# A change to a kernel

A Trainium2 kernel in Tile. Each change is traced through the code before it is run; then its result is given, and at the end why.

## The inputs

From the reference program:

~~~python
D_MODEL = 2048
BATCH = 1
SEQ = 256
DEPTH = 1
PLE_DIM = 256
D_FF = ((8 * D_MODEL // 3 + 255) // 256) * 256
MIX_WIDTH = D_MODEL
GDN_HEAD_DIM = 128
GDN_WIDTH = MIX_WIDTH // 2
GDN_HEADS = GDN_WIDTH // GDN_HEAD_DIM
SSM_HEAD_DIM = 64
SSM_WIDTH = MIX_WIDTH - GDN_WIDTH
SSM_HEADS = SSM_WIDTH // SSM_HEAD_DIM
SSM_GROUPS = 2
SSM_STATE = 128
CONV_K = 4
CHUNK = 64
EPS = 1e-6
GDN_QKV_DIM = 3 * GDN_WIDTH
SSM_XBC_DIM = SSM_WIDTH + 2 * SSM_GROUPS * SSM_STATE
IN_SIZES = (GDN_QKV_DIM, GDN_WIDTH, GDN_HEADS, GDN_HEADS, SSM_WIDTH, SSM_XBC_DIM, SSM_HEADS)
IN_DIM = sum(IN_SIZES)
IN_SPLITS = tuple(int(s) for s in np.cumsum(IN_SIZES)[:-1])
kernel_name = 'hybrid_gdn_ssd_macaron_block'
~~~

The reference program's inputs, by name, type and shape:

~~~text
x: float32 [1, 256, 2048]
p: float32 [1, 1, 256, 256]
ffn1_norm: float32 [1, 2048]
ffn1_w_gate: float32 [1, 2048, 5632]
ffn1_w_up: float32 [1, 2048, 5632]
ffn1_w_down: float32 [1, 5632, 2048]
mix_norm: float32 [1, 2048]
w_in: float32 [1, 2048, 6688]
gdn_conv_w: float32 [1, 4, 3072]
gdn_a_log: float32 [1, 8]
gdn_dt_bias: float32 [1, 8]
gdn_out_norm: float32 [1, 128]
ssm_conv_w: float32 [1, 4, 1536]
ssm_conv_b: float32 [1, 1536]
ssm_a_log: float32 [1, 16]
ssm_dt_bias: float32 [1, 16]
ssm_d: float32 [1, 16]
ssm_out_norm: float32 [1, 1024]
w_out: float32 [1, 2048, 2048]
ffn2_norm: float32 [1, 2048]
ffn2_w_gate: float32 [1, 2048, 5632]
ffn2_w_up: float32 [1, 2048, 5632]
ffn2_w_down: float32 [1, 5632, 2048]
ple_norm: float32 [1, 2048]
ple_w_gate: float32 [1, 2048, 2048]
ple_w_proj: float32 [1, 256, 2048]
ple_post_norm: float32 [1, 2048]
final_norm: float32 [2048]
~~~

## The kernel

This version passes the check below.

~~~python
from contextlib import ExitStack
import numpy as np
import concourse.bass as bass
import concourse.tile as tile
from concourse import mybir
from concourse._compat import with_exitstack
F32 = mybir.dt.float32
F32R = mybir.dt.float32r
AF = mybir.ActivationFunctionType
ALU = mybir.AluOpType
PSUM = bass.MemoryType.PSUM
P = 128
PIECE = 1024
T = 256
D = 2048
KD = D // P
F = 5632
NF = F // P
HF = NF // 2
QF = HF // 2
GH = 8
SH = 16
EPS = 1e-6
BIG = -1e30
PARAMS = [
    ("ffn1", 16), ("mix", 16), ("ffn2", 16), ("ple", 16), ("post", 16), ("final", 16),
    ("gconv", 96), ("sconv", 48), ("sbias", 12), ("snorm", 8), ("gnorm", 1), ("sd", 8),
    ("alog", 24), ("dtb", 24),
]
POFF = {}
_o = 0
for _n, _c in PARAMS:
    POFF[_n] = (_o, _c)
    _o += _c
NPAR = _o
BS = 16
LEVELS = [16, 32, 64]
WAIT = 9
WARM = 10
AHEAD = 0
NCON = P * (3 + len(LEVELS))
PER = BS * P + BS
NSC = 4 * (P // BS) * PER
def constant_pack():
    i = np.arange(P)
    r, c = i[:, None], i[None, :]
    parts = [r == c, r <= c, np.where(r <= c, 0.0, BIG)]
    for s in LEVELS:
        parts.append((r // (2 * s) == c // (2 * s)) & ((r // s) % 2 == 1) & ((c // s) % 2 == 0))
    return np.concatenate([np.asarray(a, np.float32) for a in parts], axis=1)
@with_exitstack
def tile_hybrid_block(ctx, tc, xT, pT, con, par, wgu1, wd1, wnar, win, wout, wgu2, wd2, wproj, wple, outT):
    nc = tc.nc
    act, dve, pool, pe = nc.scalar, nc.vector, nc.gpsimd, nc.tensor
    cp = ctx.enter_context(tc.tile_pool(name="cp", bufs=1))
    rawp = ctx.enter_context(tc.tile_pool(name="rawp", bufs=3))
    hip = ctx.enter_context(tc.tile_pool(name="hip", bufs=4))
    lop = ctx.enter_context(tc.tile_pool(name="lop", bufs=4))
    small = ctx.enter_context(tc.tile_pool(name="small", bufs=2))
    tp = ctx.enter_context(tc.tile_pool(name="tp", bufs=2))
    psm = ctx.enter_context(tc.tile_pool(name="psm", bufs=4, space=PSUM))
    psx = ctx.enter_context(tc.tile_pool(name="psx", bufs=4, space=PSUM))
    hT = cp.tile([P, KD, T], F32, name="hT")
    xs = cp.tile([P, KD, 2, T], F32R, name="xs")
    part = cp.tile([P, NPAR], F32, name="part")
    cont = cp.tile([P, NCON], F32, name="cont")
    ones = cp.tile([P, P], F32, name="ones")
    pool.memset(ones, 1.0)
    ident, upper, cmask = (cont[:, i * P:(i + 1) * P] for i in range(3))
    lmask = {s: cont[:, (3 + i) * P:(4 + i) * P] for i, s in enumerate(LEVELS)}
    def pv(name):
        o, c = POFF[name]
        return part[:, o:o + c]
    def over(ap, n):
        return ap.unsqueeze(1).to_broadcast([ap.shape[0], n, ap.shape[-1]])
    def mm_bank(name):
        return psm.tile([P, 2, T], F32, tag="mm", name=name)
    def mx_bank(name):
        return psx.tile([P, 512], F32, tag="mx", name=name)
    def load(src):
        raw = rawp.tile([P, 2048], F32, tag="raw", name="raw")
        nc.sync.dma_start(raw[:, :src.shape[-1]], src)
        return raw
    def split(src):
        n = src.shape[-1]
        hi = hip.tile([P, PIECE], F32R, tag="hi", name="hi")[:, :n]
        lo = lop.tile([P, PIECE], F32R, tag="lo", name="lo")[:, :n]
        act.copy(hi, src)
        dve.tensor_tensor(out=lo, in0=src, in1=hi.bitcast(F32), op=ALU.subtract)
        return hi.rearrange("p (k m) -> p k m", m=P), lo.rearrange("p (k m) -> p k m", m=P)
    def chain(ps, hi, lo, act_in, ks, first=True, last=True):
        for i, (w, k) in enumerate(ks):
            start, stop = first and i == 0, last and i == len(ks) - 1
            if not start:
                pe.matmul(ps[:, 0, :], lo[:, w, :], act_in[:, k, 0, :], start=False, stop=False,
                          skip_group_check=True)
            pe.matmul(ps, hi[:, w, :], act_in[:, k], start=start, stop=stop, skip_group_check=True)
            if start:
                pe.matmul(ps[:, 0, :], lo[:, w, :], act_in[:, k, 0, :], start=False, stop=False,
                          skip_group_check=True)
    def single(src, act_in, ks):
        ps = mm_bank("mm")
        raw = load(src)
        n = len(ks)
        step = PIECE // P
        for w in range(0, n, step):
            hi, lo = split(raw[:, w * P:(w + step) * P])
            for i in range(step):
                k = ks[w + i]
                pe.matmul(ps[:, 0, :], hi[:, i, :], act_in[:, k, 0, :], start=k == ks[0], stop=False)
                pe.matmul(ps[:, 0, :], hi[:, i, :], act_in[:, k, 1, :], start=False, stop=False)
                pe.matmul(ps[:, 0, :], lo[:, i, :], act_in[:, k, 0, :], start=False, stop=k == ks[-1])
            tick()
        return ps[:, 0, :]
    def product(srcs, act_in, ks, out):
        ps = mm_bank("mm")
        done, total = 0, len(ks)
        step = PIECE // P
        for src in srcs:
            raw = load(src)
            n = total // len(srcs)
            for w in range(0, n, step):
                m = min(step, n - w)
                hi, lo = split(raw[:, w * P:(w + m) * P])
                chain(ps, hi, lo, act_in, [(i, ks[done + i]) for i in range(m)], done == 0, done + m == total)
                done += m
                tick()
        total_of(ps, out)
    def total_of(ps, out):
        act.copy(out, ps[:, 0, :])
        dve.tensor_tensor(out=out, in0=out, in1=ps[:, 1, :], op=ALU.add)
    side = []
    def tick():
        for g in list(side):
            with tc.high_priority(offset=AHEAD):
                if next(g, g) is g:
                    side.remove(g)
    def drain(gens):
        while any(g in side for g in gens):
            tick()
    full = list(range(KD))
    def split_x(k, wname):
        w = pv(wname)[:, k:k + 1]
        act.activation(xs[:, k, 0, :], hT[:, k, :], AF.Copy, scale=w)
        dve.scalar_tensor_tensor(out=xs[:, k, 1, :], in0=hT[:, k, :], scalar=w, in1=xs[:, k, 0, :].bitcast(F32),
                                 op0=ALU.mult, op1=ALU.subtract)
    def split_into(dst, src):
        act.copy(dst[:, :, 0, :], src)
        dve.tensor_tensor(out=dst[:, :, 1, :], in0=src, in1=dst[:, :, 0, :].bitcast(F32), op=ALU.subtract)
    def sumsq(acc, src, first):
        if first:
            act.activation(acc, src, AF.Square)
            return
        sq = tp.tile([P, 2, T], F32, tag="sq", name="sq", bufs=1)
        act.activation(sq, src, AF.Square)
        pool.tensor_tensor(out=acc, in0=acc, in1=sq, op=ALU.add)
    def rsq(m, n, name):
        y = small.tile([P, n], F32, tag=f"rsq{n}", name=name)
        pool.tensor_tensor(out=y, in0=m, in1=mhalf[:, :n], op=ALU.pow)
        t = small.tile([P, n], F32, tag=f"rsqt{n}", name=name + "t")
        dve.tensor_tensor(out=t, in0=y, in1=y, op=ALU.mult)
        dve.scalar_tensor_tensor(out=t, in0=t, scalar=-0.5, in1=m, op0=ALU.mult, op1=ALU.mult)
        dve.scalar_tensor_tensor(out=y, in0=t, scalar=1.5, in1=y, op0=ALU.add, op1=ALU.mult)
        return y
    mhalf = cp.tile([P, 16], F32, name="mhalf")
    pool.memset(mhalf, -0.5)
    def stats(squares, width, name, use, wait=2):
        for _ in range(wait):
            yield
        m = small.tile([P, 2], F32, tag="rm", name=name + "m")
        banks = [mx_bank(f"{name}{c}") for c in range(2)]
        for i, sq in enumerate(squares):
            for c, ps in enumerate(banks):
                pe.matmul(ps[:, 0:1], sq[:, c * P:(c + 1) * P], ones[:, 0:1], start=i == 0,
                          stop=i == len(squares) - 1)
        for c, ps in enumerate(banks):
            dve.tensor_scalar(m[:, c:c + 1], ps[:, 0:1], 1.0 / width, EPS, op0=ALU.mult, op1=ALU.add)
        y = rsq(m, 2, name)
        if wait:
            yield
        ps = mx_bank(name + "row")
        for c in range(2):
            pe.matmul(ps[:, c * P:(c + 1) * P], y[:, c:c + 1].to_broadcast([P, P]), ident, start=True, stop=True)
        use(ps[:, :T])
    def begin(gen):
        side.append(gen)
        return gen
    def fold(acc):
        pool.tensor_tensor(out=acc[:, 0, :], in0=acc[:, 0, :], in1=acc[:, 1, :], op=ALU.add)
        return [acc[:, 0, :]]
    def new_acc():
        return tp.tile([P, 2, T], F32, tag="acc", name="acc")
    warm = small.tile([P, 1], F32, tag="warm", name="warm", bufs=1)
    act.activation(warm, ones[:, 0:1], AF.Silu)
    ps = mx_bank("warm")
    for i in range(WARM):
        pe.matmul(ps[:, 0:P], ones, ones, start=i == 0, stop=i == WARM - 1)
    dve.tensor_copy(warm, ps[:, 0:1])
    def first_tiles(outs):
        begun = ExitStack()
        start_pool = begun.enter_context(tc.tile_pool(name="start", bufs=3))
        first = [start_pool.tile([P, 2048], F32, tag="raw", name="first") for _ in range(3)]
        nc.sync.dma_start(part, par)
        for k in range(0, KD, 4):
            s = slice(k * P, (k + 4) * P)
            if k == 0:
                nc.sync.dma_start(hT[:, 0:2, :], xT[:, 0:2, :])
                nc.sync.dma_start(first[0][:, s], wgu1[0, 0, :, s])
                nc.sync.dma_start(hT[:, 2:4, :], xT[:, 2:4, :])
            else:
                nc.sync.dma_start(hT[:, k:k + 4, :], xT[:, k:k + 4, :])
                nc.sync.dma_start(first[0][:, s], wgu1[0, 0, :, s])
            nc.sync.dma_start(first[1][:, s], wgu1[0, 1, :, s])
            nc.sync.dma_start(first[2][:, s], wgu1[1, 0, :, s])
        nc.sync.dma_start(cont[:, :P], con[:, :P])
        banks = [mm_bank("mm") for _ in outs]
        for k in range(0, KD, 4):
            for i in range(k, k + 4):
                split_x(i, "ffn1")
            for ps, raw in zip(banks, first):
                hi, lo = split(raw[:, k * P:(k + 4) * P])
                chain(ps, hi, lo, xs, [(i, k + i) for i in range(4)], k == 0, k == KD - 4)
        for ps, out in zip(banks, outs):
            total_of(ps, out)
        begun.close()
    def ffn(wgu, wd, squares, next_name, start=None):
        with tc.tile_pool(name="hid", bufs=1) as hp, tc.tile_pool(name="ft", bufs=2) as ft:
            hid = hp.tile([P, HF, 2, T], F32R, name="hid")
            r = hp.tile([P, T], F32, name="r")
            rh = hp.tile([P, T], F32, name="rh")
            new = new_acc()
            def use(row):
                dve.tensor_copy(r, row)
                act.mul(rh, row, 0.5)
            gen = None
            for half in range(2):
                for f in range(0, HF, 2):
                    t = ft.tile([P, 2, T], F32, tag="t", name="t")
                    s = ft.tile([P, 2, T], F32, tag="s", name="s")
                    tiles = [(wgu[half * HF + f + j, b], out[:, j, :]) for j in range(2) for b, out in ((0, t), (1, s))]
                    if start is not None:
                        start([out for _, out in tiles[:3]])
                        tiles = tiles[3:]
                        start = None
                    for n, (w, out) in enumerate(tiles):
                        if gen is None and n == len(tiles) - 2 or len(tiles) == 1:
                            gen = begin(stats(squares(), D, "ffn", use))
                        product([w], xs, full, out)
                    drain([gen])
                    dve.tensor_tensor(out=t, in0=t, in1=over(r, 2), op=ALU.mult)
                    act.activation(t, t, AF.Silu)
                    dve.tensor_tensor(out=s, in0=s, in1=t, op=ALU.mult)
                    split_into(hid[:, f:f + 2], s)
                for o in range(0, KD, 2):
                    t = ft.tile([P, 2, T], F32, tag="t", name="t")
                    for j in range(2):
                        product([wd[half, o + j, q] for q in range(2)], hid, list(range(HF)), t[:, j, :])
                    dve.tensor_tensor(out=t, in0=t, in1=over(rh, 2), op=ALU.mult)
                    dve.tensor_tensor(out=hT[:, o:o + 2, :], in0=hT[:, o:o + 2, :], in1=t, op=ALU.add)
                    if half == 1:
                        split_x(o, next_name)
                        split_x(o + 1, next_name)
                        sumsq(new, hT[:, o:o + 2, :], o == 0)
        return new
    def token_squares():
        acc = new_acc()
        for k in range(0, KD, 2):
            sumsq(acc, hT[:, k:k + 2, :], k == 0)
        return fold(acc)
    zero = tp.tile([P, 4, P], F32, tag="acc", name="zero")
    pool.memset(zero, 0.0)
    blocks = [[tc.dram_tile([NSC], F32, name=f"blk{n}{i}") for n in "lxy"] for i in range(2)]
    def whole(t):
        return t.rearrange("(m x) -> m x", x=NSC // 4)[:, 0:P * P].rearrange("m (p f) -> p m f", f=P)
    def diagonal(t):
        return t.rearrange("(b x) -> b x", x=PER)[:, :BS * P].rearrange("b (i s) -> b i s", s=P)[:, :, 0:BS]
    acc = ffn(wgu1, wd1, token_squares, "mix", first_tiles)
    nc.sync.dma_start(cont[:, P:], con[:, P:])
    for bl in blocks:
        for t in bl[1:]:
            nc.sync.dma_start(whole(t), zero)
    with ExitStack() as mix:
        mp = mix.enter_context(tc.tile_pool(name="mp", bufs=1))
        m2 = mix.enter_context(tc.tile_pool(name="m2", bufs=2))
        oT = mp.tile([P, GH, T], F32, name="oT")
        yT = mp.tile([P, 8, T], F32, name="yT")
        r = mp.tile([P, T], F32, name="r")
        gcw = mp.tile([P, 24, 4], F32, name="gcw")
        dve.tensor_scalar(gcw, pv("gconv").rearrange("p (t k) -> p t k", k=4), 0.5, None, op0=ALU.mult)
        scw = mp.tile([P, 12, 4], F32, name="scw")
        dve.tensor_scalar(scw, pv("sconv").rearrange("p (t k) -> p t k", k=4), 0.5, None, op0=ALU.mult)
        hgn = mp.tile([P, 1], F32, name="hgn")
        dve.tensor_scalar(hgn, pv("gnorm"), 0.5, None, op0=ALU.mult)
        scb = mp.tile([P, 12], F32, name="scb")
        dve.tensor_scalar(scb, pv("sbias"), 0.5, None, op0=ALU.mult)
        def project(w0, out):
            for j in range(2):
                product([win[w0 + j]], xs, full, out[:, j, :])
        cin = mp.tile([P, 2, T + 3], F32, name="cin")
        pool.memset(cin[:, :, 0:3], 0.0)
        gen = begin(stats(fold(acc), D, "mix", lambda row: dve.tensor_copy(r, row)))
        project(0, cin[:, :, 3:])
        front = [0]
        drain([gen])
        raw = load(wnar)
        ps = mm_bank("nar")
        for k in range(0, KD, 8):
            nhi = hip.tile([P, PIECE], F32R, tag="hi", name="hi").rearrange("p (k m) -> p k m", m=P)
            nlo = lop.tile([P, PIECE], F32R, tag="lo", name="lo").rearrange("p (k m) -> p k m", m=P)
            pool.memset(nhi[:, :, 32:].bitcast(F32), 0.0)
            pool.memset(nlo[:, :, 32:].bitcast(F32), 0.0)
            rv = raw[:, k * 32:(k + 8) * 32].rearrange("p (k m) -> p k m", m=32)
            act.copy(nhi[:, :, 0:32], rv)
            dve.tensor_tensor(out=nlo[:, :, 0:32], in0=rv, in1=nhi[:, :, 0:32].bitcast(F32), op=ALU.subtract)
            chain(ps, nhi, nlo, xs, [(i, k + i) for i in range(8)], k == 0, k == 8)
        sT = tp.tile([P, 2, T], F32, tag="sq", name="sT", bufs=1)[0:32, 0, :]
        dve.tensor_tensor(out=sT, in0=ps[0:32, 0, :], in1=r[0:32, :], op=ALU.mult)
        sT1 = m2.tile([32, T], F32, tag="gct", name="sT1", bufs=1)
        dve.tensor_tensor(out=sT1, in0=ps[0:32, 1, :], in1=r[0:32, :], op=ALU.mult)
        dve.tensor_tensor(out=sT, in0=sT, in1=sT1, op=ALU.add)
        sc = mp.tile([P, 2, 32], F32, name="sc")
        sp = mp.tile([P, 2, 24], F32, name="sp")
        s1 = mp.tile([P, 2, 24], F32, name="s1")
        s2 = mp.tile([P, 2, 24], F32, name="s2")
        s3 = mp.tile([P, 2, 24], F32, name="s3")
        dt = sp[:, :, 8:24]
        ea = mp.tile([P, 24], F32, name="ea")
        gl = mp.tile([P, 2, 32], F32, name="gl")
        beta = mp.tile([P, 2, GH], F32, name="beta")
        gc = mp.tile([P, 2, 24], F32, name="gc")
        dte = mp.tile([P, 24], F32, name="dte")
        ngc = mp.tile([P, 2, 24], F32, name="ngc")
        gct = m2.tile([64, P], F32, tag="gct", name="gct", bufs=1)
        rows = tc.dram_tile([2, 32, P], F32, name="rows")
        egc = mp.tile([P, GH], F32, name="egc")
        negc = mp.tile([P, GH], F32, name="negc")
        def scalars():
            yield
            ps = mx_bank("scp")
            for c in range(2):
                pe.transpose(ps[:, c * 32:(c + 1) * 32], sT[:, c * P:(c + 1) * P], ident[0:32, 0:32])
            dve.tensor_copy(sc, ps[:, 0:64].rearrange("p (c n) -> p c n", c=2))
            dve.tensor_tensor(out=sp, in0=sc[:, :, 0:24], in1=over(pv("dtb"), 2), op=ALU.add)
            dve.scalar_tensor_tensor(out=s1, in0=sp, scalar=-1.0, in1=sp, op0=ALU.mult, op1=ALU.max)
            act.activation(s1, s1, AF.Exp, scale=-1.0)
            dve.tensor_scalar(s2, s1, 2.0, None, op0=ALU.add)
            dve.reciprocal(s2, s2)
            dve.tensor_tensor(out=s1, in0=s1, in1=s2, op=ALU.mult)
            dve.tensor_tensor(out=s2, in0=s1, in1=s1, op=ALU.mult)
            dve.tensor_scalar(s3, s2, 2.0 / 17, None, op0=ALU.mult)
            for n in (15, 13, 11, 9, 7, 5, 3):
                dve.scalar_tensor_tensor(out=s3, in0=s3, scalar=2.0 / n, in1=s2, op0=ALU.add, op1=ALU.mult)
            dve.scalar_tensor_tensor(out=s3, in0=s3, scalar=2.0, in1=s1, op0=ALU.add, op1=ALU.mult)
            dve.scalar_tensor_tensor(out=sp, in0=sp, scalar=0.0, in1=s3, op0=ALU.max, op1=ALU.add)
            act.activation(ea, pv("alog"), AF.Exp)
            pool.memset(gl[:, :, 24:32], 0.0)
            dve.scalar_tensor_tensor(out=gl[:, :, 0:24], in0=sp, scalar=-1.0, in1=over(ea, 2), op0=ALU.mult, op1=ALU.mult)
            act.activation(beta, sc[:, :, 24:32], AF.Exp, scale=-1.0)
            dve.tensor_scalar(beta, beta, 1.0, None, op0=ALU.add)
            dve.reciprocal(beta, beta)
            for _ in range(3):
                yield
            ps = mx_bank("gcp")
            pe.matmul(ps[:, 0:64], upper, gl.rearrange("p c n -> p (c n)"), start=True, stop=True)
            pe.matmul(ps[:, 64:88], ones, gl[:, 0, 0:24], start=True, stop=True)
            dve.tensor_copy(gc, ps[:, 0:64].rearrange("p (c n) -> p c n", c=2)[:, :, 0:24])
            dve.tensor_tensor(out=dte, in0=ps[:, 64:88], in1=gc[:, 0, :], op=ALU.subtract)
            act.activation(dte, dte, AF.Exp)
            dve.tensor_scalar(ngc, gc, -1.0, None, op0=ALU.mult)
            ps = mx_bank("gct")
            pe.matmul(ps[0:64, 0:P], gl.rearrange("p c n -> p (c n)"), upper, start=True, stop=True)
            dve.tensor_copy(gct, ps[0:64, 0:P])
            nc.gpsimd.dma_start(rows.rearrange("c n i -> (c n) i"), gct)
            act.activation(egc, gc[:, 1, 0:GH], AF.Exp)
            dve.tensor_scalar(negc, egc, -1.0, None, op0=ALU.mult)
        scalars_done = begin(scalars())
        def conv_silu(w0, cw, cb, outs):
            if w0 not in front:
                project(w0, cin[:, :, 3:])
            dve.tensor_tensor(out=cin[:, :, 3:], in0=cin[:, :, 3:], in1=over(r, 2), op=ALU.mult)
            u = m2.tile([P, 2, T], F32, tag="u", name="u", bufs=1)
            for j in range(2):
                if cb is None:
                    act.activation(u[:, j, :], cin[:, j, 0:T], AF.Copy, scale=cw[:, j, 0:1])
                else:
                    act.activation(u[:, j, :], cin[:, j, 0:T], AF.Identity, bias=cb[:, j:j + 1],
                                   scale=cw[:, j, 0:1])
                for k in range(1, 4):
                    dve.scalar_tensor_tensor(out=u[:, j, :], in0=cin[:, j, k:k + T], scalar=cw[:, j, k:k + 1],
                                             in1=u[:, j, :], op0=ALU.mult, op1=ALU.add)
            th = m2.tile([P, 2, T], F32, tag="th", name="th", bufs=1)
            act.activation(th, u, AF.Tanh)
            dve.scalar_tensor_tensor(out=outs, in0=th, scalar=1.0, in1=u, op0=ALU.add, op1=ALU.mult)
        def silu_gate(w0):
            t = m2.tile([P, 2, T], F32, tag="u", name="zt", bufs=1)
            th = m2.tile([P, 2, T], F32, tag="th", name="zth", bufs=1)
            project(w0, t)
            dve.tensor_tensor(out=t, in0=t, in1=over(r, 2), op=ALU.mult)
            act.activation(th, t, AF.Tanh, scale=0.5)
            dve.scalar_tensor_tensor(out=t, in0=th, scalar=1.0, in1=t, op0=ALU.add, op1=ALU.mult)
            return t
        def spread(src):
            d = m2.tile([P, 4, P], F32, tag="dec", name="dec")
            nc.gpsimd.dma_start(d.rearrange("p (c n) i -> p c n i", c=src.shape[0]),
                                src.unsqueeze(0).to_broadcast([P, *src.shape]))
            return d
        def decay(d, c):
            pool.tensor_tensor(out=d, in0=d, in1=over(cmask, 4), op=ALU.add)
            for m in range(4):
                act.activation(d[:, m, :], d[:, m, :], AF.Exp, bias=c[m])
        NB = 4 * (P // BS)
        def gdn_pair(i, KQ, V):
            h0 = 2 * i
            mats = [(c, hh) for c in range(2) for hh in range(2)]
            tok = [slice(c * P, (c + 1) * P) for c in range(2)]
            d = spread(rows[:, h0:h0 + 2, :])
            yield
            yield
            decay(d, [ngc[:, c, h0 + hh:h0 + hh + 1] for c, hh in mats])
            sq = tp.tile([P, 2, T], F32, tag="sq", name="ksq", bufs=1)
            act.activation(sq, KQ[:, :, 1, :], AF.Square)
            yield
            ss = g2.tile([P, 8], F32, tag="ss", name="ss")
            kk = []
            for c in range(2):
                ps = mx_bank("kk")
                for hh in range(2):
                    pe.matmul(ps[:, hh * T:(hh + 1) * T], KQ[:, hh, 0, tok[c]], KQ[:, hh, :, tok[c]],
                              start=True, stop=True)
                kk.append(ps)
                for hh in range(2):
                    m = 2 * c + hh
                    junk = g2.tile([P, P], F32, tag="junk", name="junk")
                    dve.scalar_tensor_tensor(out=junk, in0=ps[:, hh * T:hh * T + P], scalar=1.0, in1=ident,
                                             op0=ALU.mult, op1=ALU.mult, accum_out=ss[:, m:m + 1])
            ps = mx_bank("ss")
            for m, (c, hh) in enumerate(mats):
                pe.matmul(ps[:, m:m + 1], sq[:, hh, tok[c]], ones[:, 0:1], start=True, stop=True)
            dve.tensor_copy(ss[:, 4:8], ps[:, 0:4])
            dve.tensor_scalar(ss, ss, EPS, None, op0=ALU.add)
            rs = rsq(ss, 8, "rs")
            c1 = g2.tile([P, 4], F32, tag="c1", name="c1")
            dve.tensor_tensor(out=c1, in0=rs[:, 0:4], in1=rs[:, 0:4], op=ALU.mult)
            dve.tensor_tensor(out=c1.rearrange("p (c h) -> p c h", c=2), in0=c1.rearrange("p (c h) -> p c h", c=2),
                              in1=beta[:, :, h0:h0 + 2], op=ALU.mult)
            LA = g2.tile([P, 4, 2, P], F32, tag="LA", name="LA", bufs=3)
            for m, (c, hh) in enumerate(mats):
                dve.scalar_tensor_tensor(
                    out=LA[:, m, :, :], in0=kk[c][:, hh * T:(hh + 1) * T].rearrange("p (a i) -> p a i", a=2),
                    scalar=c1[:, m:m + 1], in1=over(d[:, m, :], 2), op0=ALU.mult, op1=ALU.mult)
            LT = LA[:, :, 0, :]
            irk = g2.tile([P, 4], F32, tag="irk", name="irk")
            dve.tensor_tensor(out=irk, in0=ss[:, 0:4], in1=rs[:, 0:4], op=ALU.mult)
            rq = g2.tile([P, 4], F32, tag="rq", name="rq")
            dve.tensor_scalar(rq, rs[:, 4:8], float(P) ** -0.5, None, op0=ALU.mult)
            kdw = g2.tile([P, 2], F32, tag="kdw", name="kdw")
            dve.tensor_tensor(out=kdw, in0=c1[:, 0:2], in1=dte[:, h0:h0 + 2], op=ALU.mult)
            yield
            bl, bx, by = blocks[i % 2]
            nc.sync.dma_start(whole(bl), LT)
            Lb = g2.tile([NB, BS, BS], F32, tag="Lb", name="Lb", bufs=1)
            Xb = g2.tile([NB, BS, BS], F32, tag="Xb", name="Xb", bufs=1)
            tb = g2.tile([NB, BS * BS // 4], F32, tag="tb", name="tb", bufs=1)
            nc.sync.dma_start(Lb, diagonal(bl))
            pool.memset(Xb, 0.0)
            pool.memset(Xb.rearrange("p i c -> p (i c)")[:, 0:BS * BS:BS + 1], 1.0)
            for j in range(BS - 1):
                n = BS - 1 - j
                t = tb[:, :n * (j + 1)].rearrange("p (n c) -> p n c", c=j + 1)
                pool.tensor_tensor(out=t, in0=Lb[:, j, j + 1:].unsqueeze(2).to_broadcast([NB, n, j + 1]),
                                  in1=over(Xb[:, j, 0:j + 1], n), op=ALU.mult)
                pool.tensor_tensor(out=Xb[:, j + 1:, 0:j + 1], in0=Xb[:, j + 1:, 0:j + 1], in1=t, op=ALU.subtract)
            pool.tensor_copy(Lb, Xb.rearrange("p i c -> p c i"))
            nc.sync.dma_start(diagonal(bx), Xb)
            nc.sync.dma_start(diagonal(by), Lb)
            X = g2.tile([P, 4, P], F32, tag="X", name="X", bufs=1)
            Y = g2.tile([P, 4, P], F32, tag="Y", name="Y", bufs=1)
            nc.sync.dma_start(X, whole(bx))
            nc.sync.dma_start(Y, whole(by))
            ps = mx_bank("vt")
            for m, (c, hh) in enumerate(mats):
                pe.transpose(ps[:, m * P:(m + 1) * P], V[:, hh, tok[c]], ident)
            xv = g2.tile([P, 4, P], F32, tag="xv", name="xv")
            for m in range(4):
                act.mul(xv[:, m, :], ps[:, m * P:(m + 1) * P], irk[:, m:m + 1])
            yield
            ps = mx_bank("kt")
            for hh in range(2):
                pe.transpose(ps[:, hh * P:(hh + 1) * P], KQ[:, hh, 0, tok[0]], ident)
            kd = g2.tile([P, 2, P], F32, tag="kd", name="kd")
            for hh in range(2):
                act.mul(kd[:, hh, :], ps[:, hh * P:(hh + 1) * P], kdw[:, hh:hh + 1])
            for _ in range(WAIT):
                yield
            def four(lhs, rhs, name):
                ps = mx_bank(name)
                for m in range(4):
                    pe.matmul(ps[:, m * P:(m + 1) * P], lhs[:, m, :], rhs[:, m, :], start=True, stop=True)
                return ps.rearrange("p (m i) -> p m i", i=P)
            Q = g2.tile([P, 4, P], F32, tag="Q", name="Q")
            for s in LEVELS:
                ps = four(LT, X, f"ip{s}")
                dve.tensor_tensor(out=Q, in0=ps, in1=over(lmask[s], 4), op=ALU.mult)
                yield
                yield
                px = four(Y, Q, f"ix{s}") if s != LEVELS[-1] else None
                ps = four(Q, Y, f"iy{s}")
                if px is not None:
                    dve.tensor_tensor(out=X, in0=X, in1=px, op=ALU.subtract)
                dve.tensor_tensor(out=Y, in0=Y, in1=ps, op=ALU.subtract)
                yield
            def two(lhs, rhs, name):
                ps = mx_bank(name)
                for hh in range(2):
                    pe.matmul(ps[:, hh * P:(hh + 1) * P], lhs[hh], rhs[:, hh, :], start=True, stop=True)
                return ps[:, 0:T].rearrange("p (h v) -> p h v", h=2)
            S = g2.tile([P, 2, P], F32, tag="S", name="S", bufs=1)
            qs = g2.tile([P, 2, P], F32, tag="qs", name="qs", bufs=1)
            o = g2.tile([P, 4, P], F32, tag="Q", name="o")
            y0, y1 = xv[:, 0:2, :], xv[:, 2:4, :]
            ps = two([Y[:, hh, :] for hh in range(2)], y0, "y0")
            dve.tensor_copy(y0, ps)
            yield
            yield
            ps = two([kd[:, hh, :] for hh in range(2)], y0, "st")
            dve.tensor_copy(S, ps)
            ps = two([LA[:, hh, 1, :] for hh in range(2)], y0, "o0")
            act.copy(o[:, 0:2, :], ps)
            yield
            pk = two([KQ[:, hh, 0, tok[1]] for hh in range(2)], S, "ks")
            pq = two([KQ[:, hh, 1, tok[1]] for hh in range(2)], S, "qs")
            for hh in range(2):
                dve.scalar_tensor_tensor(out=y1[:, hh, :], in0=pk[:, hh, :], scalar=negc[:, h0 + hh:h0 + hh + 1],
                                         in1=y1[:, hh, :], op0=ALU.mult, op1=ALU.add)
                act.mul(qs[:, hh, :], pq[:, hh, :], egc[:, h0 + hh:h0 + hh + 1])
            yield
            ps = two([Y[:, 2 + hh, :] for hh in range(2)], y1, "y1")
            dve.tensor_copy(y1, ps)
            yield
            ps = two([LA[:, 2 + hh, 1, :] for hh in range(2)], y1, "o1")
            dve.tensor_tensor(out=o[:, 2:4, :], in0=ps, in1=qs, op=ALU.add)
            so = g2.tile([P, 4], F32, tag="so", name="so")
            for m in range(4):
                junk = g2.tile([P, P], F32, tag="junk", name="junk")
                act.activation(junk, o[:, m, :], AF.Square, accum_out=so[:, m:m + 1])
            rq2 = g2.tile([P, 4], F32, tag="rq2", name="rq2")
            dve.scalar_tensor_tensor(out=rq2, in0=rq, scalar=1.0 / P, in1=rq, op0=ALU.mult, op1=ALU.mult)
            dve.tensor_tensor(out=rq2, in0=rq2, in1=so, op=ALU.mult)
            dve.tensor_scalar(rq2, rq2, EPS, None, op0=ALU.add)
            ro = rsq(rq2, 4, "ro")
            dve.tensor_tensor(out=ro, in0=ro, in1=rq, op=ALU.mult)
            for m in range(4):
                act.mul(o[:, m, :], o[:, m, :], ro[:, m:m + 1])
            for _ in range(4):
                yield
            ps = mx_bank("ot")
            for m, (c, hh) in enumerate(mats):
                pe.transpose(ps[:, hh * T + c * P:hh * T + (c + 1) * P], o[:, m, :], ident)
            act.copy(oT[:, h0:h0 + 2, :], ps.rearrange("p (h t) -> p h t", h=2))
        gdn_pool = ExitStack()
        g2 = gdn_pool.enter_context(tc.tile_pool(name="g2", bufs=2))
        gdn = []
        for i in range(4):
            KQ = g2.tile([P, 2, 2, T], F32, tag="KQ", name="KQ", bufs=3)
            V = g2.tile([P, 2, T], F32, tag="V", name="V", bufs=1)
            for which in range(3):
                j = 6 * i + 2 * which
                conv_silu(j, gcw[:, j:j + 2, :], None, V if which == 2 else KQ[:, :, which, :])
            drain([scalars_done])
            gdn.append(gdn_pair(i, KQ, V))
            side.append(gdn[-1])
        BC = mp.tile([P, 2, 2, T], F32, name="BC")
        for which in range(2):
            conv_silu(24 + 2 * which, scw[:, 2 * which:2 * which + 2, :], scb[:, 2 * which:2 * which + 2], BC[:, which, :, :])
        CB = mp.tile([P, 4, P], F32, name="CB")
        Bt = mp.tile([P, 2, P], F32, name="Bt")
        def ssd_start():
            yield
            ps = mx_bank("cb")
            for c in range(2):
                for g in range(2):
                    pe.matmul(ps[:, (2 * c + g) * P:(2 * c + g + 1) * P], BC[:, 0, g, c * P:(c + 1) * P],
                              BC[:, 1, g, c * P:(c + 1) * P], start=True, stop=True)
            dve.tensor_copy(CB, ps.rearrange("p (n i) -> p n i", i=P))
            ps = mx_bank("bt")
            for g in range(2):
                pe.transpose(ps[:, g * P:(g + 1) * P], BC[:, 0, g, 0:P], ident)
            act.copy(Bt, ps[:, 0:T].rearrange("p (g n) -> p g n", g=2))
        side.append(ssd_start())
        def ssd_quad(i, XS):
            g = i // 2
            h0 = 4 * i
            ds = [spread(rows[c:c + 1, 8 + h0:12 + h0, :]) for c in range(2)]
            er = m2.tile([P, 2, P], F32, tag="er", name="er", bufs=1)
            for hh in range(2):
                nc.gpsimd.dma_start(er[64 * hh:64 * hh + 64],
                                    rows[1, 8 + h0:12 + h0, :].rearrange("(j h) l -> h j l", h=2)[hh:hh + 1]
                                    .to_broadcast([64, 2, P]))
            yield
            yield
            for c in range(2):
                decay(ds[c], [ngc[:, c, 8 + h0 + n:9 + h0 + n] for n in range(4)])
            act.activation(er, er, AF.Exp)
            ps = mx_bank("xt")
            for c in range(2):
                for j in range(2):
                    pe.transpose(ps[:, (2 * c + j) * P:(2 * c + j + 1) * P], XS[:, j, c * P:(c + 1) * P], ident)
            xd = m2.tile([P, 2, 4, 64], F32, tag="xd", name="xd", bufs=1)
            for c in range(2):
                dve.tensor_tensor(out=xd[:, c], in0=ps[:, c * T:(c + 1) * T].rearrange("p (h v) -> p h v", h=4),
                                  in1=dt[:, c, h0:h0 + 4].unsqueeze(2).to_broadcast([P, 4, 64]), op=ALU.mult)
            xe = m2.tile([P, 4, 64], F32, tag="xe", name="xe", bufs=1)
            dve.tensor_tensor(out=xe, in0=xd[:, 0],
                              in1=dte[:, 8 + h0:12 + h0].unsqueeze(2).to_broadcast([P, 4, 64]), op=ALU.mult)
            for c in range(2):
                dve.tensor_tensor(out=ds[c], in0=ds[c], in1=over(CB[:, 2 * c + g, :], 4), op=ALU.mult)
            yield
            yield
            ps = mx_bank("ss0")
            pe.matmul(ps[:, 0:T], Bt[:, g, :], xe.rearrange("p h v -> p (h v)"), start=True, stop=True)
            St = m2.tile([P, 2, P], F32, tag="St", name="St", bufs=1)
            act.copy(St, ps[:, 0:T].rearrange("p (j v) -> p j v", j=2))
            yield
            py = mx_bank("py")
            for j in range(2):
                for hh in range(2):
                    for c in range(2):
                        pe.matmul(py[hh * 64:(hh + 1) * 64, j * T + c * P:j * T + (c + 1) * P],
                                  xd[:, c, 2 * j + hh, :], ds[c][:, 2 * j + hh, :], start=True, stop=True)
            ps = mx_bank("yo")
            for j in range(2):
                pe.matmul(ps[:, j * P:(j + 1) * P], St[:, j, :], BC[:, 1, g, P:T], start=True, stop=True)
            dve.tensor_tensor(out=er, in0=ps[:, 0:T].rearrange("p (j l) -> p j l", j=2), in1=er, op=ALU.mult)
            for j in range(2):
                t = 2 * i + j
                dve.scalar_tensor_tensor(out=yT[:, t, :], in0=XS[:, j, :], scalar=pv("sd")[:, t:t + 1],
                                         in1=py[:, j * T:(j + 1) * T], op0=ALU.mult, op1=ALU.add)
            dve.tensor_tensor(out=yT[:, 2 * i:2 * i + 2, P:T], in0=yT[:, 2 * i:2 * i + 2, P:T], in1=er, op=ALU.add)
        ssd = []
        for i in range(4):
            XS = m2.tile([P, 2, T], F32, tag="XS", name="XS")
            conv_silu(28 + 2 * i, scw[:, 4 + 2 * i:6 + 2 * i, :], scb[:, 4 + 2 * i:6 + 2 * i], XS)
            ssd.append(ssd_quad(i, XS))
            side.append(ssd[-1])
        def scale_group(g, row):
            for t in range(4 * g, 4 * g + 4):
                dve.scalar_tensor_tensor(out=yT[:, t, :], in0=yT[:, t, :], scalar=pv("snorm")[:, t:t + 1],
                                         in1=row, op0=ALU.mult, op1=ALU.mult)
            for t in range(4 * g, 4 * g + 4, 2):
                split_into(osp[:, 8 + t:10 + t], yT[:, t:t + 2, :])
        op = None
        for g in range(2):
            sacc = new_acc()
            for i in (2 * g, 2 * g + 1):
                z = silu_gate(36 + 2 * i)
                drain([ssd[i]])
                dve.scalar_tensor_tensor(out=yT[:, 2 * i:2 * i + 2, :], in0=yT[:, 2 * i:2 * i + 2, :], scalar=0.5, in1=z,
                                         op0=ALU.mult, op1=ALU.mult)
                sumsq(sacc, yT[:, 2 * i:2 * i + 2, :], i == 2 * g)
            if op is None:
                drain(gdn)
                gdn_pool.close()
                op = mix.enter_context(tc.tile_pool(name="op", bufs=1))
                osp = op.tile([P, 16, 2, T], F32R, name="osp")
            begin(stats(fold(sacc), 512, "sn", lambda row, g=g: scale_group(g, row)))
        for i in range(4):
            z = silu_gate(44 + 2 * i)
            dve.scalar_tensor_tensor(out=z, in0=oT[:, 2 * i:2 * i + 2, :], scalar=hgn, in1=z,
                                     op0=ALU.mult, op1=ALU.mult)
            split_into(osp[:, 2 * i:2 * i + 2], z)
        drain(list(side))
        acc2 = new_acc()
        order = list(range(8, 16)) + list(range(8))
        for o in range(0, KD, 2):
            t = m2.tile([P, 2, T], F32, tag="u", name="wo", bufs=1)
            for j in range(2):
                product([wout[o + j]], osp, order, t[:, j, :])
            dve.tensor_tensor(out=hT[:, o:o + 2, :], in0=hT[:, o:o + 2, :], in1=t, op=ALU.add)
            split_x(o, "ffn2")
            split_x(o + 1, "ffn2")
            sumsq(acc2, hT[:, o:o + 2, :], o == 0)
    fp = ctx.enter_context(tc.tile_pool(name="fp", bufs=1))
    praw = fp.tile([P, 2, T], F32, name="praw")
    nc.gpsimd.dma_start(praw, pT)
    psp = fp.tile([P, 2, 2, T], F32R, name="psp")
    split_into(psp, praw)
    pp = fp.tile([P, KD, T], F32, name="pp")
    pacc = new_acc()
    def embed():
        for b in range(2):
            raw = load(wproj[b])
            yield
            for o in range(8):
                if o % 4 == 0:
                    hi, lo = split(raw[:, o * 2 * P:(o + 4) * 2 * P])
                    yield
                t = 8 * b + o
                ps = mx_bank("pj").rearrange("p (a t) -> p a t", a=2)
                chain(ps, hi, lo, psp, [(2 * (o % 4) + k, k) for k in range(2)])
                total_of(ps, pp[:, t, :])
                if t % 2:
                    sumsq(pacc, pp[:, t - 1:t + 1, :], t == 1)
                yield
    begin(embed())
    acc = ffn(wgu2, wd2, lambda: fold(acc2), "ple")
    with tc.tile_pool(name="f2", bufs=2) as f2:
        rh = fp.tile([P, T], F32, name="rh")
        rp = fp.tile([P, T], F32, name="rp")
        def scale_embed(row):
            act.mul(rp, row, 0.5)
            for k in range(KD):
                dve.scalar_tensor_tensor(out=pp[:, k, :], in0=pp[:, k, :], scalar=pv("post")[:, k:k + 1], in1=rp,
                                         op0=ALU.mult, op1=ALU.mult)
        gens = [begin(stats(fold(acc), D, "ple", lambda row: act.mul(rh, row, 0.5))),
                begin(stats(fold(pacc), D, "post", scale_embed))]
        new = new_acc()
        squares = []
        for o in range(0, KD, 2):
            last = o == KD - 2
            t = f2.tile([P, 2, T], F32, tag="t", name="t")
            for j, n in ((0, 1), (1, 1)) if last else ((0, 2),):
                v = t[:, j:j + n, :]
                if last and j == 1:
                    ps = single(wple[o + j], xs, full)
                    dve.tensor_tensor(out=v, in0=ps.unsqueeze(1), in1=over(rh, 1), op=ALU.mult)
                else:
                    for i in range(j, j + n):
                        product([wple[o + i]], xs, full, t[:, i, :])
                    drain(gens)
                    dve.tensor_tensor(out=v, in0=v, in1=over(rh, n), op=ALU.mult)
                act.activation(v, v, AF.Tanh)
                dve.scalar_tensor_tensor(out=v, in0=v, scalar=1.0, in1=pp[:, o + j:o + j + n, :],
                                         op0=ALU.add, op1=ALU.mult)
                h = hT[:, o + j:o + j + n, :]
                dve.tensor_tensor(out=h, in0=h, in1=v, op=ALU.add)
                if last:
                    sq = f2.tile([P, T], F32, tag="sql", name="sql")
                    act.activation(sq, h[:, 0, :], AF.Square)
                    squares.append(sq)
                else:
                    sumsq(new, h, o == 0)
                    if o == KD - 4:
                        squares += fold(new)
                for k in range(o + j, o + j + n):
                    act.mul(pp[:, k, :], hT[:, k, :], pv("final")[:, k:k + 1])
        def finish(row):
            for k, n in ((0, 1), (1, 1), (2, 2), (4, 4), (8, 4), (12, 4)):
                dve.tensor_tensor(out=pp[:, k:k + n, :], in0=pp[:, k:k + n, :], in1=over(row, n), op=ALU.mult)
                nc.sync.dma_start(outT[:, k:k + n, :], pp[:, k:k + n, :])
        for _ in stats(squares, D, "final", finish, 0):
            pass
def _columns(w, tiles):
    k, m = w.shape
    a = w.reshape(k // P, P, m // P, P).transpose(2, 1, 0, 3)
    return np.ascontiguousarray(a[tiles]).reshape(len(tiles), P, k)
def _down(w):
    a = w.reshape(2, 2, QF, P, KD, P).transpose(0, 4, 1, 3, 2, 5)
    return np.ascontiguousarray(a).reshape(2, KD, 2, P, QF * P)
def _up(g, u):
    both = np.stack([_columns(g, list(range(NF))), _columns(u, list(range(NF)))], axis=1)
    return np.ascontiguousarray(both)
def _rows(v):
    return v.reshape(-1, P).T
def kernel(**inputs):
    import concourse.bacc as _bacc
    from concourse.bass_utils import run_bass_kernel_spmd as _run
    a = {k: np.asarray(v) for k, v in inputs.items()}
    x, p = a["x"][0], a["p"][0, 0]
    w_in = a["w_in"][0]
    q, k, v = (list(range(8 * i, 8 * i + 8)) for i in range(3))
    gdn = []
    for i in range(4):
        for part in (k, q, v):
            gdn += part[2 * i:2 * i + 2]
    main = np.concatenate([w_in[:, :4096], w_in[:, 4112:6672]], axis=1)
    tiles = gdn + list(range(48, 52)) + list(range(40, 48)) + list(range(32, 40)) + list(range(24, 32))
    narrow = np.concatenate([w_in[:, 4096:4104], w_in[:, 6672:6688], w_in[:, 4104:4112]], axis=1)
    gconv = a["gdn_conv_w"][0].reshape(4, 24, P).transpose(2, 1, 0)[:, gdn, :]
    sord = list(range(8, 12)) + list(range(8))
    sconv = a["ssm_conv_w"][0].reshape(4, 12, P).transpose(2, 1, 0)[:, sord, :]
    sbias = _rows(a["ssm_conv_b"][0])[:, sord]
    vec = {
        "ffn1": _rows(a["ffn1_norm"][0]), "mix": _rows(a["mix_norm"][0]), "ffn2": _rows(a["ffn2_norm"][0]),
        "ple": _rows(a["ple_norm"][0]), "post": _rows(a["ple_post_norm"][0]), "final": _rows(a["final_norm"]),
        "gconv": gconv.reshape(P, 96), "sconv": sconv.reshape(P, 48), "sbias": sbias,
        "snorm": _rows(a["ssm_out_norm"][0]), "gnorm": _rows(a["gdn_out_norm"][0]),
        "sd": _rows(np.repeat(a["ssm_d"][0], 64)),
        "alog": np.broadcast_to(np.concatenate([a["gdn_a_log"][0], a["ssm_a_log"][0]]), (P, 24)),
        "dtb": np.broadcast_to(np.concatenate([a["gdn_dt_bias"][0], a["ssm_dt_bias"][0]]), (P, 24)),
    }
    every = list(range(KD))
    proj = a["ple_w_proj"][0].reshape(2, P, 2, 8, P).transpose(2, 1, 3, 0, 4)
    arrays = {
        "xT": x.T.reshape(KD, P, T).transpose(1, 0, 2),
        "pT": p.T.reshape(2, P, T).transpose(1, 0, 2),
        "con": constant_pack(),
        "par": np.concatenate([vec[n] for n, _ in PARAMS], axis=1),
        "wgu1": _up(a["ffn1_w_gate"][0], a["ffn1_w_up"][0]),
        "wd1": _down(a["ffn1_w_down"][0]),
        "wnar": narrow.reshape(KD, P, 32).transpose(1, 0, 2).reshape(P, 512),
        "win": _columns(main, tiles),
        "wout": _columns(a["w_out"][0].reshape(2, 1024, D)[::-1].reshape(D, D), every),
        "wgu2": _up(a["ffn2_w_gate"][0], a["ffn2_w_up"][0]),
        "wd2": _down(a["ffn2_w_down"][0]),
        "wproj": proj.reshape(2, P, 2048),
        "wple": _columns(a["ple_w_gate"][0], every),
    }
    nc = _bacc.Bacc("TRN2", target_bir_lowering=False, num_devices=1)
    feeds, args = {}, []
    for name, arr in arrays.items():
        arr = np.ascontiguousarray(arr)
        feeds[f"in_{name}"] = arr
        args.append(nc.dram_tensor(f"in_{name}", arr.shape, mybir.dt.from_np(arr.dtype), kind="ExternalInput").ap())
    args.append(nc.dram_tensor("out_T", (P, KD, T), F32, kind="ExternalOutput").ap())
    with tile.TileContext(nc) as tc:
        tile_hybrid_block(tc, *args)
    r = _run(nc, [feeds], core_ids=[0])
    out = np.asarray(r.results[0]["out_T"])
    return np.ascontiguousarray(out.transpose(2, 1, 0).reshape(T, D))[None]
~~~

## The check

Each version is built for the chip and then run in the instruction-level simulator with its race detector on. The run must end, and the outputs must be finite and agree with the reference within bounds. A version can fail by a data race, a semaphore race, a deadlock, NaN or inf, wrong values, a read of memory that it has not written, or a refusal by the build. The simulator fills memory that was never written with NaN and refuses most reads of bytes that still belong to an earlier tile. Tile gives a tile its slot at its first write; tiles of one tag take their slots in the order in which the code first writes them, while other ready work may be reordered; a deadlock over slots is found when the kernel is built.

## Change 1, to the kernel above

~~~diff
--- before.py
+++ after.py
@@ -490,7 +490,7 @@
             kd = g2.tile([P, 2, P], F32, tag="kd", name="kd")
             for hh in range(2):
                 act.mul(kd[:, hh, :], ps[:, hh * P:(hh + 1) * P], kdw[:, hh:hh + 1])
-            for _ in range(WAIT):
+            for _ in range(WAIT + (3 if i == 0 else 0)):
                 yield
             def four(lhs, rhs, name):
                 ps = mx_bank(name)
~~~

### Trace

1. The single hunk: for pair `i == 0`, `for _ in range(WAIT ...)` goes from 9 to 12 yields; pairs 1 to 3 keep 9. No shape, index or operand changes. Touched indirectly are the code positions of pair 0's later work: `mx` banks (psx, 4 slots), and g2 tags `X`, `Y`, `S`, `qs` (1 slot each), `Q`, `xv`, `kd` (2), `LA`, `KQ` (3).

2. How far apart do the pairs run? `product` over 16 k-tiles with `step` = 8 ticks twice; `project` calls it twice, giving 4 ticks; pairs 1 to 3 are each preceded by three `conv_silu`, giving 12 ticks. `drain([scalars_done])` runs before pair 0 is appended, and adds no tick later because scalars have ended. Counting ticks from pair 0's append, segment n of pair 1 runs at tick 12+n, and of pair 2 at 24+n. Within a tick `for g in list(side)` runs pair 0 before pair 1.

3. Segments of a pair with 9 waits: 1 `spread`; 3 `decay`; 4 `kk`, `LA`; 5 DMAs into `X`, `Y` and `vt`; 6 `kt`, then yields 6 to 14. Level 16: `ip16` in 15, `ix16`/`iy16` in 17. Level 32: 18 and 20. Level 64: 21 and 23. Then `y0` 24, `st`/`o0` 26, `ks`/`qs` 27, `y1` 28, `o1` 29, `ot` 33.

4. Pair 0 after the change shifts by 3 from `ip16` on: `ip16` 18, `ix16` 20, `ip32` 21, `ip64` 24, `iy64` 26, `y0` 27, `st` 29, `ks` 30, `y1` 31, `o1` 32, `ot` 36. Pair 1 does not move: `X`/`Y` DMA 17, `ip16` 27, `ix16` and `iy16` 29.

5. Tag `X`, one slot: pair 1's `nc.sync.dma_start(X, whole(bx))` at tick 17 needs pair 0's X released. The last use of pair 0's X is `four(LT, X, "ip64")`, now at tick 24. Pair 1 first reads its X in `ip16` at tick 27. The bank of pair 0's `ip64` precedes pair 1's `ip16` bank in code order, so X closes.

6. Tag `Y`, one slot: pair 1's `nc.sync.dma_start(Y, whole(by))` at tick 17 needs pair 0's Y released. The last read of pair 0's Y is `two([Y[:, 2 + hh, :] for hh in range(2)], y1, "y1")`, now at tick 31. Pair 1 first reads its Y in `px = four(Y, Q, f"ix{s}")` at tick 29. Does anything make pair 0's tick 31 follow pair 1's tick 29?

7. Both matmuls write a fresh `mx` tile: `ps = mx_bank(name)` with `tag="mx"`. Tiles of a tag are first written in code order, so pair 1's `ix16` bank (tick 29) must be first written before pair 0's `y1` bank (tick 31). The four slots do not loosen this, since it concerns order of first writes, not only the count.

8. The cycle: pair 1's `ix16` matmul waits for pair 1's Y data; that DMA waits for the sole Y slot; the slot waits for pair 0's `y1` matmul; that matmul waits for its `mx` tile's turn, behind `ix16`. Nothing in the loop can move. Reordering other ready work does not help, because every member is tied by data or by slot.

9. Check against the unchanged count: there `y1` of pair 0 stands at tick 28 and `ix16` of pair 1 at 29, so the release comes first in code. One extra yield would put `y1` at 29, still ahead because pair 0 runs first in a tick. With three it is two ticks too late. The position agrees with the constant `WAIT = 9`.

10. Remaining places. `xv`: pair 2's `vt` at tick 29 fills the third `xv`, which needs pair 0's released at `o1`, tick 32; the `vt` bank is held meanwhile, an added strain but only one of four banks. `blocks[0]` is read back by pair 0 at tick 5 and rewritten by pair 2 at 29, so DRAM reuse is unaffected. `KQ` for pair 3 waits for pair 0's `ks`, tick 30, outside the `mx` order. No operand becomes uninitialised.

11. Weighing: the slot cycle through `Y` and `mx` holds on every schedule and is met while building, before values or races could show. The forecast is a deadlock.

Verdict before the run: it deadlocks (chance of passing: 4 in 100).

### Result

The version deadlocked.

~~~text
DeadlockException: Deadlock detected!
Tile er_9279 (needed by I-9280, InstDMACopy from kernel.py::596) is waiting for a slot of tag 'er' (without tag= or offset=, a tile's tag is its name) of pool 'm2' (bufs=1); all of that tag's slots are held by er_9072.
Tile Y_7706 (needed by I-7708, InstDMACopy from kernel.py::479) is waiting for a slot of tag 'Y' (without tag= or offset=, a tile's tag is its name) of pool 'g2' (bufs=1); all of that tag's slots are held by Y_7284.
Tile KQ_7951 (needed by I-8126, InstTensorScalarPtr from kernel.py::393) is waiting for a slot of tag 'KQ' (without tag= or offset=, a tile's tag is its name) of pool 'g2' (bufs=3); all of that tag's slots are held by KQ_6803, KQ_7064, KQ_7486.
Tile rq_8108 (needed by I-8109, InstTensorScalarPtr from kernel.py::455) is waiting for a slot of tag 'rq' (without tag= or offset=, a tile's tag is its name) of pool 'g2' (bufs=2); all of that tag's slots are held by rq_7201, rq_7623.
Tile dec_9070 (needed by I-9071, InstDMACopy from kernel.py::404) is waiting for a slot of tag 'dec' (without tag= or offset=, a tile's tag is its name) of pool 'm2' (bufs=2); all of that tag's slots are held by dec_8522, dec_9068.
Tile u_8358 (needed by I-8359, InstActivation from kernel.py::384) is waiting for a slot of tag 'u' (without tag= or offset=, a tile's tag is its name) of pool 'm2' (bufs=1); all of that tag's slots are held by u_8115.
Tile X_8210 (needed by I-8212, InstDMACopy from kernel.py::478) is waiting for a slot of tag 'X' (without tag= or offset=, a tile's tag is its name) of pool 'g2' (bufs=1); all of that tag's slots are held by X_7705.
Tile mm_8682 (needed by I-8689, InstMatmult from kernel.py::97) is waiting for a slot of tag 'mm' (without tag= or offset=, a tile's tag is its name) of pool 'psm' (bufs=4); all of that tag's slots are held by mm_8370, mm_8421, mm_8499, mm_8554.
[cut]
~~~

## Trying a fix

Steps 6 to 8 found this: the message's `Y_7706`, pair 1's, waits while `Y_7284`, pair 0's, holds the one `Y` slot. A repair must restore the pairs' spacing; giving pairs 1 to 3 the same three yields does so without a second `Y` slot.

~~~diff
--- before.py
+++ after.py
@@ -491,5 +491,5 @@
             for hh in range(2):
                 act.mul(kd[:, hh, :], ps[:, hh * P:(hh + 1) * P], kdw[:, hh:hh + 1])
-            for _ in range(WAIT + (3 if i == 0 else 0)):
+            for _ in range(WAIT + 3):
                 yield
             def four(lhs, rhs, name):
~~~

Pair 1's `ix16` moves from tick 29 to 32, behind pair 0's `y1` at 31, and later pairs keep that distance. The new strain is `xv`: pair 2's `vt` bank at 29 waits for pair 0's `o1` at 32, and pair 3's at 41 for 44, leaving three `mx` banks to circulate. `kt` at 30 still follows `st` at 29. No space is added, so a pass is likely. Chance of passing: 85 in 100.

The patched version passed the check.

The run confirms that the patched version builds and meets the check; it was not run on a chip. It does not test the forecast's account of `vt`, `xv` and `kt` by itself. The patch cures the fault: pair 0 keeps its 12 yields and `y1` at 31 precedes `ix16` at 32. It gives up the `i == 0` restriction, so pairs 1 to 3 also start `ip16` three ticks later. The try's "must" is too strong: a second `Y` slot would also remove pair 1's wait for pair 0's `y1`, though that repair was not run.

## Why change 1 failed

The rule that decides the case is the check's own statement: a tile gets its slot at its first write, and tiles of one tag are first written in code order. A release that needs an `mx` bank must therefore stand in code ahead of any `mx` write that waits for that release. Before the change the pairs' equal waits protected the single `Y` slot, with `y1` at tick 28 and `ix16` at 29.

On a chip. The build stops while the instructions are being ordered, so no program exists and nothing reaches a chip.

The trace in hindsight. Steps 6 to 8 decided it, and their tick counts hold.

Step 10 misleads on `KQ`: "tick 30, outside the `mx` order". The `ks` and `qs` matmuls that release it write `mx` banks at 30, behind `ix16` at 29, so that wait hangs on the same cycle, and the message lists `KQ_7951`.

Step 9's remark that one extra yield leaves `y1` ahead was not run; the order it gives, pair 0 first within tick 29, is right for `Y`. The patched version bears out the `Y` cause, since it keeps three extra yields for pair 0 and changes only the spacing. The other waits of the message were not tested separately.

To carry over. When a change delays one of several interleaved generators, take each tag and recount the tick of a tile's last reader against the first reader of the tile that takes the slot over, which in a tag of one slot is the next tile of that tag. Then check whether both readers, or the work they depend on, also write tiles of a shared tag whose order of first writes is fixed.
